# A change to a kernel

A Trainium2 kernel in raw Bass. Each change is traced through the code before it is run; then its result is given, and at the end why.

## The inputs

From the reference program:

~~~python
D_MODEL = 1024
BATCH = 1
SEQ = 256
DEPTH = 2
HEAD_DIM = 64
A_HEADS = 8
B_HEADS = 8
M_HEADS = 4
M_HEAD_DIM = 128
BRANCH_WIDTH = 512
N_BRANCH = 3
MOBA_BLOCK = 256
MOBA_TOPK = 3
IDX_HEADS = 8
IDX_DIM = 64
IDX_TOPK_MAX = 256
N_MEM = 256
ROPE_THETA = 500000.0
ROT_FRACTION = 4
Q_BLOCK = 128
RMS_EPS = 1e-6
IN_WIDTHS = (
    BRANCH_WIDTH, BRANCH_WIDTH, BRANCH_WIDTH, BRANCH_WIDTH,
    BRANCH_WIDTH, BRANCH_WIDTH, BRANCH_WIDTH, BRANCH_WIDTH,
    IDX_HEADS * IDX_DIM, IDX_DIM, IDX_HEADS,
    BRANCH_WIDTH, BRANCH_WIDTH,
    N_BRANCH * D_MODEL,
)
IN_COLS = sum(IN_WIDTHS)
GLA_HEADS = 4
GLA_WIDTH = GLA_HEADS * HEAD_DIM
GLA_GATE_RANK = 16
GLA_TAU = 16.0
GLA_CHUNK = 64
RWKV_HEADS = 4
RWKV_WIDTH = RWKV_HEADS * HEAD_DIM
RWKV_DECAY_RANK = 64
RWKV_ICLR_RANK = 64
RWKV_VRES_RANK = 32
RWKV_GATE_RANK = 160
RWKV_GN_EPS = 64e-5
NSA_HEADS = 8
NSA_KV_HEADS = 2
NSA_WIDTH = NSA_HEADS * HEAD_DIM
NSA_KV_WIDTH = NSA_KV_HEADS * HEAD_DIM
NSA_CMP_BLOCK = 32
def setup_inputs(seed=0):
    out = dict(first_inputs(seed))
    for name, value in second_inputs(seed + 1).items():
        if name != "x":
            out[name + "_2"] = value
    return out
def setup_inputs(seed=0):
    import zlib
    import numpy as np
    out = dict(_drawn_inputs(seed))
    spreads = {}
    factors = {'norm_g': 3.803,
     'mem_norm_g': 8.0,
     'final_g': 2.699,
     'gla_w_a2_2': 3.524,
     'gla_b_a_2': 8.0,
     'gla_ln_w_2': 7.358,
     'gla_ln_b_2': 8.0,
     'rwkv_mu_vres_2': 3.957,
     'rwkv_w2_2': 8.0,
     'rwkv_a0_2': 8.0,
     'rwkv_v0_2': 8.0,
     'rwkv_k_k_2': 40.163,
     'rwkv_k_a_2': 6.683,
     'rwkv_ln_w_2': 8.0,
     'rwkv_ln_b_2': 33.752,
     'nsa_pos_k_2': 64.0,
     'nsa_pos_v_2': 47.053}
    for name, (base, spread) in spreads.items():
        noise = np.random.default_rng([zlib.crc32(name.encode()), seed]).standard_normal(out[name].shape)
        drawn = base * np.exp(spread * noise) if base else spread * noise
        out[name] = jnp.asarray(drawn.astype(out[name].dtype))
    for name, factor in factors.items():
        out[name] = (out[name] * factor).astype(out[name].dtype)
    return out
~~~

## The kernel

This version passes the check below. Parts that the changes do not touch are left out, as marked.

~~~python
from contextlib import ExitStack
import numpy as np
import concourse.bass as bass
from concourse import mybir
P = 128
F32 = mybir.dt.float32
F32R = mybir.dt.float32r
ALU = mybir.AluOpType
ACT = mybir.ActivationFunctionType
AX_X = mybir.AxisListType.X
D = 1024
S = 256
NT = S // P
# ... lines 14 to 17 left out
HD = 64
# ... lines 19 to 32 left out
class Count:
    def __init__(self, ctx, nc, name):
        self.sem = ctx.enter_context(nc.semaphore(name))
        ctx.sems.append(self.sem)
        self.n = 0
class Scope(ExitStack):
    def __init__(self):
        super().__init__()
        self.sems = []
class Lane:
    def __init__(self, ctx, nc, eng, name):
        self.eng = eng
        self.chain = Count(ctx, nc, name)
        self.open = {}
    def done(self, ins, signal=None):
        c = signal or self.chain
        ins.then_inc(c.sem, 1)
        c.n += 1
        self.open[c] = c.n
# ... lines 52 to 55 left out
class Weights:
    def __init__(self, ctx, nc, chip, banks, name, steps, plain=(), shared={}):
        self.shared = shared
        self.nc, self.chip, self.banks = nc, chip, banks
        self.items, self.first, self.last = [], {}, {}
        self.kth, self.split_items, used = {}, [], 0
        for s, parts, last_use in steps:
            self.first[s] = len(self.items)
            for n, (src, nk, w) in enumerate(parts):
                i = len(self.items)
                final = n == len(parts) - 1 and last_use is not None
                used += not final
                self.items.append((src, nk, w, (self.sums(s)[0], last_use) if final else used))
                if s not in plain:
                    self.kth[i] = len(self.split_items)
                    self.split_items.append(i)
            self.last[s] = len(self.items) - 1
        self.landed = [Count(ctx, nc, f"{name}_landed{i}") for i in range(RAW)]
        self.hi_ready, self.lo_ready, self.used = (Count(ctx, nc, f"{name}_{n}") for n in ("high_ready", "low_ready", "used"))
        self.to_split = 0
# ... lines 76 to 90 left out
    def load(self, sp, l, start, stop):
        for i in range(start, stop):
            src, nk, w, _ = self.items[i]
# ... lines 94 to 99 left out
            sp.dma_start(self.raw(i)[:, 0:nk, 0:w], src(l)).then_inc(self.landed[i % RAW].sem, 16)
    def high(self, act, upto):
        while self.to_split < len(self.items) and self.to_split <= upto:
# ... lines 103 to 110 left out
            self.nc.scalar.copy(self.part(i, 0)[:, 0:nk, 0:w], self.raw(i)[:, 0:nk, 0:w]).then_inc(self.hi_ready.sem, 1)
    def low(self, pool):
        for k, i in enumerate(self.split_items):
            _, nk, w, _ = self.items[i]
            pool.wait_ge(self.hi_ready.sem, k + 1)
            self.nc.gpsimd.tensor_tensor(self.part(i, 1)[:, 0:nk, 0:w], self.raw(i)[:, 0:nk, 0:w],
                                         self.part(i, 0)[:, 0:nk, 0:w], ALU.subtract).then_inc(self.lo_ready.sem, 1)
    def multiply(self, pe, s, n, hi, lo, tiles=range(NT), parts_in=None):
        banks, name, k0, opens, closes = self.sums(s)
        i = self.first[s] + n
        _, nk, w, _ = self.items[i]
# ... lines 122 to 125 left out
        products = [(c, a, lo_w) for c in range(nk) for a, lo_w in ((hi, 0), (lo, 0), (hi, 1))]
        if parts_in is not None:
            products = [(c, a, lo_w) for a, lo_w in ((hi, 0), (hi, 1), (lo, 0)) for c in range(nk)]
        elif early:
            products.sort(key=lambda p: p[2])
        for t in tiles:
# ... lines 132 to 136 left out
            for p, (c, a, lo_w) in enumerate(products):
                if early and t == tiles[0] and p == (2 * nk if parts_in is None else nk):
                    pe.wait_ge(self.lo_ready.sem, self.kth[i] + 1)
                if parts_in is not None and t == tiles[0] and p == 2 * nk:
# ... lines 141 to 147 left out
class Banks:
    def __init__(self, ctx, nc, name, aps, uses):
        self.aps = aps
        self.at = {u: i for i, u in enumerate(uses)}
        assert len(self.at) == len(uses)
        self.filled = Count(ctx, nc, name + "_filled")
        self.emptied = [Count(ctx, nc, f"{name}_emptied{i}") for i in range(len(aps))]
# ... lines 155 to 180 left out
    def empty(self, lane, ins, use):
        i, n = self.at[use], len(self.aps)
        c = self.emptied[i % n]
        c.n = i // n
        lane.done(ins, c)
class Places:
    def __init__(self, ctx, nc):
        self.ctx, self.nc, self.offset = ctx, nc, {}
    def __call__(self, name, shape):
        self.offset[name] = -(-self.nc.sbuf_base // 32) * 32
        return self.ctx.enter_context(self.nc.sbuf_tensor(name, shape, F32))
    def over(self, name, place, shape, skip=0):
        return self.nc.alloc_sbuf_tensor_at(name, shape, F32R, offset=self.offset[place] + 4 * skip)
def close_layer(nc, sems):
    nc.all_engine_barrier()
    engines = (nc.gpsimd, nc.sync, nc.scalar, nc.vector, nc.tensor)
# ... lines 197 to 202 stand in the diff
            return ctx.enter_context(nc.sbuf_tensor(name, shape, dtype))
        self.x = sb("x", [P, NT, D])
        self.xT = sb("xT", [P, KC, S], F32R)
        self.raw = sb("raw", [P, RAW, 2, HALF])
        self.parts = sb("parts", [P, SPLIT, 2, 2, HALF], F32R)
        self.ident = sb("ident", [P, P])
        self.cbias = sb("cbias", [P, NT, S])
        self.ps = ctx.enter_context(nc.psum_tensor("ps", [P, 8, HALF], F32))
    def bank(self, i):
        return self.ps[:, i, :]
def first_prologue(nc, chip, A):
    with Scope() as ctx:
        c_in, m_in = Count(ctx, nc, "consts_in"), Count(ctx, nc, "memory_in")
        raw = ctx.enter_context(nc.sbuf_tensor("mem_raw", [P, NT, D], F32))
        junk = ctx.enter_context(nc.sbuf_tensor("mem_junk", [P, D], F32))
# ... lines 218 to 224 stand in the diff
            sp.dma_start(chip.ident[:], A["ident"]).then_inc(m_in.sem, 16)
            for dst, src in ((chip.x, A["x"].rearrange("b (t p) d -> p (b t) d", p=P)), (chip.cbias, A["cbias"]),
                             (chip.rope1, A["rope1"])):
                sp.dma_start(dst[:], src).then_inc(c_in.sem, 16)
            sp.wait_ge(c_in.sem, 48)
        @block.scalar
        def _(act):
            lane = Lane(ctx, nc, act, "act0")
            act.wait_ge(m_in.sem, 32)
            for t in range(NT):
                lane.done(nc.scalar.activation(junk[:], raw[:, t, :], ACT.Square, accum_out=ss[:, 0, t:t + 1]), sq)
# ... lines 236 to 238 left out
        @block.vector
        def _(dve):
            lane = Lane(ctx, nc, dve, "dve0")
            dve.wait_ge(sq.sem, 2)
            lane.done(nc.vector.tensor_scalar(ss[:, 1, :], ss[:, 0, :], 1.0 / D, RMS_EPS, ALU.mult, ALU.add), sc)
# ... lines 244 to 253 left out
        @block.tensor
        def _(pe):
            pe.wait_ge(sc.sem, 3)
            for i in range(KC // 2):
                b = tp.fill(pe, ("mem", i))
                for c in range(2):
                    for t in range(NT):
                        ins = pe.transpose(b[:, c * S + t * P:c * S + t * P + P],
                                           raw[:, t, (2 * i + c) * P:(2 * i + c + 1) * P], chip.ident[:])
                tp.full(ins)
IDX = [("i", t, g) for t in range(NT) for g in range(2)]
ATT = ([("a", t, g) for t in range(NT) for g in range(2)] + [("m", t, 0) for t in range(NT)]
# ... lines 266 to 268 left out
def nkeys(kind, t):
    return S if kind == "m" else P * (t + 1)
def first_layers(nc, chip, A, layers=DEPTH):
    ctx = Scope()
    with ctx:
        sb = Places(ctx, nc)
        H = sb("H", [P, NT, IN1])
        H_lo = sb.over("H_low", "H", [P, NT, IN1])
        M = sb("M", [P, NT, D])
        M_lo = sb.over("M_low", "M", [P, NT, D])
        QKT = sb("QKT", [P, 5, 4, S])
        ysT = sb.over("ysT", "QKT", [P, 12, S])
# ... lines 281 to 285 left out
        sm = sb("sm", [P, 2, 4, S])
        PT = sb("PT", [P, 2, NT, 4, P])
        mn_hi = sb.over("mn_high", "sm", [P, KC, S])
        mn_lo = sb.over("mn_low", "PT", [P, KC, S])
# ... lines 290 to 296 left out
        nmx = sb("nmx", [P, len(ATT), 4])
        den = sb("den", [P, len(ATT), 4])
        rden = sb("rden", [P, len(ATT), 4])
        up = sm[:, 0, 0:2, :].rearrange("p a s -> p (a s)")
# ... lines 301 to 319 left out
        TP = Banks(ctx, nc, "tp", [chip.bank(2), chip.bank(3)], tp_uses)
# ... lines 321 to 329 left out
        sc_full, sc_read = Count(ctx, nc, "scores_full"), Count(ctx, nc, "scores_read")
        relu_ok, relu_used = Count(ctx, nc, "relu_ready"), Count(ctx, nc, "relu_used")
        mx_ok, p_ok = Count(ctx, nc, "max_ready"), Count(ctx, nc, "p_ready")
        pt_full, pt_ok = Count(ctx, nc, "pT_full"), Count(ctx, nc, "pT_ready")
# ... lines 334 to 338 left out
        scb = chip.ps[:, 4:6, :].rearrange("p a (b n) -> p (a b) n", b=2)
        ptb = chip.ps[:, 6:8, :]
        def smv(a, j):
            kind, t, g = ATT[a]
            return sm[:, a % 2, j, 0:nkeys(kind, t)]
        def turned(b, n=2):
            return b[:, 0:n * S].rearrange("p (c t) -> p c t", c=n)
        with nc.Fori(0, layers) as l:
# ... lines 347 to 362 left out
            with nc.Block() as block:
# ... lines 364 to 371 left out
                def _(pe):
# ... lines 373 to 392 left out
                    def scores(n):
                        kind, t, g = GROUPS1[n]
                        if n >= 1:
                            pe.wait_ge(sc_read.sem, n)
                        for s in (0, 2, 1, 3):
                            j = HEAD[s]
                            h = 4 * g + j
                            nk = S if kind == "i" else nkeys(kind, t)
# ... lines 401 to 406 left out
                    def turn_p(a):
                        kind, t, g = ATT[a]
# ... lines 409 to 415 left out
                        ins.then_inc(pt_full.sem, 1)
                    def values(a):
                        kind, t, g = ATT[a]
# ... lines 419 to 487 left out
                def _(act):
                    lane = act_lane
                    for t in range(NT):
                        lane.done(nc.scalar.activation(H[:, 0, t * D:(t + 1) * D], x[:, t, :], ACT.Square,
                                                       accum_out=st[:, 0, t:t + 1]), h_sq)
# ... lines 493 to 517 left out
                    for k in range(max(len(late_parts), len(GROUPS1) + 2)):
# ... lines 519 to 535 left out
                        if 0 <= a - 1 < len(ATT):
                            kind, t, g = ATT[a - 1]
                            nk = nkeys(kind, t) // P
                            act.wait_ge(pt_full.sem, a)
# ... lines 540 to 543 left out
                        if k < len(IDX):
# ... lines 545 to 547 left out
                            lane.done(nc.scalar.activation(sm[:, k % 2], scb, ACT.Relu,
                                                           scale=float(HD) ** -0.5), sc_read)
                        elif a < len(ATT):
                            act.wait_ge(mx_ok.sem, a + 1)
                            for j in range(4):
                                lane.done(nc.scalar.activation(smv(a, j), smv(a, j), ACT.Exp, bias=nmx[:, a, j:j + 1],
                                                               accum_out=den[:, a, j:j + 1]),
# ... lines 555 to 572 left out
                def _(dve):
# ... lines 574 to 606 left out
                    def rope(c0, nh):
                        X = H[:, :, c0:c0 + nh * HD].rearrange("p t (h d) -> p t h d", d=HD)
# ... lines 609 to 640 left out
                    def top(t):
                        nk = P * (t + 1)
# ... lines 643 to 652 left out
                    def output(a):
                        kind, t, g = ATT[a]
# ... lines 655 to 664 left out
                    for k in range(len(GROUPS1) + 2):
                        a = k - len(IDX)
                        if k < len(IDX):
                            _, t, g = IDX[k]
                            dve.wait_ge(sc_read.sem, k + 1)
# ... lines 670 to 676 left out
                        elif a < len(ATT):
                            kind, t, g = ATT[a]
                            nk = nkeys(kind, t)
                            dve.wait_ge(sc_full.sem, k + 1)
                            if a >= 2:
                                dve.wait_ge(pt_full.sem, a - 1)
# ... lines 683 to 685 left out
                            else:
                                bias = (chip.cbias if kind == "a" else bbias)[:, t, 0:nk].unsqueeze(1).to_broadcast([P, 4, nk])
# ... lines 688 to 691 left out
                            lane.done(v.tensor_reduce(nmx[:, a, :], s_, AX_X, ALU.max,
                                                      negate=True), mx_ok)
# ... lines 694 to 705 left out
                    for i in range(6):
# ... lines 707 to 710 left out
                        TP.empty(lane, v.tensor_tensor(H_lo[:, :, c0:c0 + 256].rearrange("p t (c n) -> p c t n", c=2),
                                                       turned(b).rearrange("p c (t n) -> p c t n", t=NT),
# ... lines 713 to 715 left out
                    def m_low(h):
                        for i in (2 * h, 2 * h + 1):
                            b = TP.read(dve, ("m", i))
                            dve.wait_ge(m_hi.sem, i + 1)
                            TP.empty(lane, v.tensor_tensor(M_lo[:, :, 2 * i * P:(2 * i + 2) * P].rearrange("p t (c n) -> p c t n", c=2),
                                                           turned(b).rearrange("p c (t n) -> p c t n", t=NT),
                                                           hT[:, 2 * i:2 * i + 2, :].rearrange("p c (t n) -> p c t n", t=NT),
                                                           ALU.subtract), ("m", i))
                    for s in steps:
# ... lines 725 to 727 left out
                        for t in range(NT):
# ... lines 729 to 733 left out
                            else:
# ... lines 735 to 737 left out
                                lane.done(v.tensor_tensor(dst, dst, up, ALU.add), m_ok if n == 2 else None)
# ... lines 739 to 741 left out
                    for h in range(2):
                        for t in range(NT):
                            b = PJ.read(dve, (("out", h), t))
                            xs = x[:, t, h * HALF:(h + 1) * HALF]
                            PJ.empty(lane, v.tensor_tensor(xs, b[:, :], xs, ALU.add), (("out", h), t))
# ... lines 747 to 765 left out
RWKV_GN_EPS = 64e-5
NC = 15
GROUPS2 = [(k, t, g) for k in "swc" for t in range(NT) for g in range(2)]
def second_prologue(nc, chip, A):
    with Scope() as ctx:
        c_in, g_in = Count(ctx, nc, "consts2_in"), Count(ctx, nc, "final_gain_in")
        s_sq, s_ms, s_rt, s_rs = (Count(ctx, nc, n) for n in ("fin_squares", "fin_mean", "fin_root", "fin_scaled"))
        fg = ctx.enter_context(nc.sbuf_tensor("final_gain", [P, D], F32))
        junk = ctx.enter_context(nc.sbuf_tensor("fin_junk", [P, D], F32))
        ss = ctx.enter_context(nc.sbuf_tensor("fin_ss", [P, 3, NT], F32))
        block = ctx.enter_context(nc.Block())
        @block.sync
        def _(sp):
            sp.dma_start(fg[:], A["final_g"].partition_broadcast(P)).then_inc(g_in.sem, 16)
            for dst, src in ((chip.rope2, A["rope2"]), (chip.cmpb, A["cmpb"]),
                             (chip.rowv, A["rowv"]), (chip.ones, A["ones"]), (chip.masks, A["masks"]), (chip.reset, A["reset"])):
                sp.dma_start(dst[:], src).then_inc(c_in.sem, 16)
            sp.wait_ge(c_in.sem, 96)
        @block.scalar
        def _(act):
            lane = Lane(ctx, nc, act, "act_f")
            for t in range(NT):
                lane.done(nc.scalar.activation(junk[:], chip.x[:, t, :], ACT.Square, accum_out=ss[:, 0, t:t + 1]), s_sq)
                lane.settle()
            act.wait_ge(s_ms.sem, 1)
            lane.done(nc.scalar.activation(ss[:, 2, :], ss[:, 1, :], ACT.Sqrt), s_rt)
        @block.vector
        def _(dve):
            lane = Lane(ctx, nc, dve, "dve_f")
            lane.done(nc.vector.memset(chip.vfirst[:, :, :], 0.0))
            dve.wait_ge(s_sq.sem, NT)
            lane.done(nc.vector.tensor_scalar(ss[:, 1, :], ss[:, 0, :], 1.0 / D, RMS_EPS, ALU.mult, ALU.add), s_ms)
            dve.wait_ge(s_rt.sem, 1)
            lane.done(nc.vector.reciprocal(ss[:, 0, :], ss[:, 2, :]))
            dve.wait_ge(g_in.sem, 16)
            lane.settle()
            for t in range(NT):
                lane.done(nc.vector.scalar_tensor_tensor(out=chip.x[:, t, :], in0=chip.x[:, t, :], scalar=ss[:, 0, t:t + 1],
                                                         in1=fg[:, :], op0=ALU.mult, op1=ALU.mult), s_rs)
            lane.settle()
def second_layers(nc, chip, A, layers=DEPTH):
    ctx = Scope()
    with ctx:
        sb = Places(ctx, nc)
        x, xT, masks = chip.x, chip.xT, chip.masks
        H = sb("H2", [P, NT, IN2])
        H_lo = sb.over("H2_low", "H2", [P, NT, IN2])
# ... lines 813 to 836 left out
        SP = sb("SP", [P, 4, P])
# ... lines 838 to 851 left out
        nmx = sb("nmx2", [P, len(GROUPS2), 4])
        den = sb("den2", [P, len(GROUPS2), 4])
# ... lines 854 to 858 left out
        def carve(part, shape):
            n = int(np.prod(shape))
# ... lines 861 to 863 left out
            names = "abcd"[:len(shape)]
            return arena[:, o:o + n].rearrange(f"p ({' '.join(names)}) -> p {' '.join(names)}", **dict(zip(names, shape)))
        qT = carve("nsa", [4, S])
        KT = carve("nsa", [8, S])
        sm = carve("nsa", [2, 4, S])
# ... lines 869 to 874 left out
        x_lo = sb.over("x_low", "arena", [P, KC, S])
        x1_lo = sb.over("x1_low", "FT", [P, KC, S])
        carve("ffn", [FC, S])
        aT = sb.over("aT", "arena", [P, FC, S])
# ... lines 879 to 921 left out
        TP = Banks(ctx, nc, "tp2", [chip.bank(2), chip.bank(3)], tp)
# ... lines 923 to 930 left out
        scb = chip.ps[:, 4:6, :].rearrange("p a (b n) -> p (a b) n", b=2)
        ptb = chip.ps[:, 6:8, :]
        ev = {}
        def E(name):
            if name not in ev:
                ev[name] = Count(ctx, nc, "e_" + name)
            return ev[name]
# ... lines 938 to 940 left out
        def turned(b, n=2):
            return b[:, 0:n * S].rearrange("p (c t) -> p c t", c=n)
        def both(b):
            return b[:, :].rearrange("p (c t) -> p c t", c=2)
        def keys(g):
            return P * (GROUPS2[g][1] + 1) if GROUPS2[g][0] != "c" else P
        with nc.Fori(0, layers) as l:
          with nc.Block() as block:
# ... lines 949 to 961 left out
            def _(pe):
# ... lines 963 to 1031 left out
                def hidden():
                    b = TP.fill(pe, ("hd",))
                    pe.wait_ge(E("gelu").sem, 1)
                    for n in range(4):
                        ins = pe.transpose(b[:, n * 2 * NC:(n + 1) * 2 * NC], ge[0][0:2 * NC, n // 2, (n % 2) * P:(n % 2) * P + P],
                                           chip.ident[0:2 * NC, 0:2 * NC])
# ... lines 1038 to 1044 left out
                    b = TP.fill(pe, ("vc",))
                    for g in range(2):
                        for f in range(2):
                            ins = pe.matmul(b[:, g * HD:(g + 1) * HD], HID[:, 1, f, g * P:(g + 1) * P], w2v[:, f, :],
                                            start=(f == 0), stop=(f == 1))
                    TP.full(ins)
                def scores(a):
                    kind, t, g = GROUPS2[a]
                    if a >= 1:
                        pe.wait_ge(E("sc_read").sem, a)
                    if kind == "c":
                        TP.drained(pe, ("vc",))
                    for s in (0, 2, 1, 3):
                        h = 4 * g + HEAD[s]
                        r = slice(64 * (h % 2), 64 * (h % 2) + 64)
                        k = {"s": KT[r, g], "w": KT[r, 2 + g], "c": kcT[r, g]}[kind]
                        ins = pe.matmul(scb[:, s, 0:keys(a)], qT[r, h // 2, t * P:(t + 1) * P], k[:, 0:keys(a)],
                                        start=True, stop=True)
                    ins.then_inc(E("sc_full").sem, 1)
                def turn_p(a):
                    pe.wait_ge(E("p").sem, a + 1)
                    if a >= 1:
                        pe.wait_ge(E("pt").sem, a)
                    for kt in range(keys(a) // P):
                        for s in range(4):
                            ins = pe.transpose(ptb[:, kt, s * P:(s + 1) * P], sm[:, a % 2, s, kt * P:(kt + 1) * P], chip.ident[:])
                    ins.then_inc(E("pt_full").sem, 1)
                def values(a):
                    kind, t, g = GROUPS2[a]
                    b = TP.fill(pe, ("o", a))
                    pe.wait_ge(E("pt").sem, a + 1)
                    n = keys(a) // P
                    for s in range(4):
                        for kt in range(n):
                            v = vcp[:, g, :] if kind == "c" else H[:, kt, {"s": NVS, "w": NVW}[kind] + g * HD:][:, 0:HD]
# ... lines 1080 to 1254 left out
            @block.scalar
            def _(act):
                lane = act_lane
                sc = nc.scalar
                for i in range(4):
                    b = TP.read(act, ("x", i))
                    lane.done(sc.copy(xT[:, 2 * i:2 * i + 2, :], turned(b)), E("x_high"))
# ... lines 1262 to 1267 left out
                def take_in(j):
                    for t in range(NT):
                        b = PJ.read(act, (("in", j), t))
                        c0, w = cols[j]
                        PJ.empty(lane, sc.copy(H[:, t, c0:c0 + w], b[:, 0:w]), (("in", j), t))
# ... lines 1273 to 1275 left out
                for i in range(9):
                    b = TP.read(act, ("f", i))
                    n = len(WIN[2 * i:2 * i + 2])
                    TP.empty(lane, sc.activation(FT[:, 2 * i:2 * i + n, :], turned(b, n), ACT.Copy,
                                                 scale=0.125 if i == 0 else 1.0), ("f", i))
# ... lines 1281 to 1286 left out
                for c in range(2):
                    ins = sc.activation(BON[:, c, :], b[:, c * S:(c + 1) * S], ACT.Sigmoid, bias=vec[:, V_V0 + c:V_V0 + c + 1])
                    lane.done(ins) if c == 0 else TP.empty(lane, ins, ("mv",))
                b = TP.read(act, ("mw",))
                for c in range(2):
                    ins = sc.activation(LD[:, 2 + c, :], b[:, c * S:(c + 1) * S], ACT.Sigmoid, bias=vec[:, V_W0 + c:V_W0 + c + 1])
                    lane.done(ins) if c == 0 else TP.empty(lane, ins, ("mw",))
                b = TP.read(act, ("ma",))
                for c in range(2):
                    ins = sc.activation(IC[:, c, :], b[:, c * S:(c + 1) * S], ACT.Sigmoid, bias=vec[:, V_A0 + c:V_A0 + c + 1])
                    lane.done(ins) if c == 0 else TP.empty(lane, ins, ("ma",))
                b = TP.read(act, ("mg",))
                TP.empty(lane, sc.copy(GT[:, :, :], both(b)), ("mg",))
                lane.done(sc.activation(EN[:, :, :], FT[:, F_GG:F_GG + 2, :], ACT.Sigmoid), E("gg_sig"))
                for j in range(MIXED + 1, len(cols)):
                    pace(("in", j), lambda: take_in(j))
                for i in range(2):
                    b = TP.read(act, ("q", i))
                    TP.empty(lane, sc.copy(qT[:, 2 * i:2 * i + 2, :], turned(b)), ("q", i))
                act.wait_ge(E("az").sem, 1)
                lane.done(sc.activation(GQt[:, :, :], GQt[:, :, :], ACT.Exp, scale=-1.0))
                lane.settle()
                lane.done(sc.activation(GQt[:, :, :], GQt[:, :, :], ACT.Ln, bias=1.0), E("lnz"))
                for i in range(4):
                    b = TP.read(act, ("d", i))
                    TP.empty(lane, sc.copy(KT[:, 2 * i:2 * i + 2, :], turned(b)), ("d", i))
                lane.settle()
                lane.done(sc.activation(gate[:, :, :], H[:, :, NGT:NGT + 24], ACT.Sigmoid), E("gate"))
                G = len(GROUPS2)
                for a in range(G + 1):
                    if a == 0:
                        act.wait_ge(E("cum").sem, 1)
                        lane.done(sc.activation(EP[:, :, :], CUM[:, :, :], ACT.Exp), E("exps"))
                        lane.done(sc.activation(EE[:, :, :], EE[:, :, :], ACT.Exp), E("exps"))
                    if a == 1:
                        lane.done(sc.activation(EN[:, :, :], CUM[:, 2:4, :], ACT.Exp, scale=-1.0), E("exps"))
                        lane.done(sc.activation(EM[:, :, :], EM[:, :, :], ACT.Exp), E("exps"))
                    if a == 6:
                        act.wait_ge(E("ge_in").sem, 1)
                        lane.done(sc.activation(ge[2][0:2 * NC], ge[1][0:2 * NC], ACT.Sigmoid, scale=2.0 * 0.7978845608028654), E("ge_sig"))
# ... lines 1327 to 1329 left out
                    if a >= 1:
                        act.wait_ge(E("pt_full").sem, a)
                        if a - 1 >= 2:
                            act.wait_ge(TP.filled.sem, TP.at[("o", a - 3)] + 1)
                        n = keys(a - 1) // P
                        lane.done(sc.copy(PT[:, (a - 1) % 2, 0:n, :], ptb[:, 0:n, :]), E("pt"))
                    if a < G:
                        act.wait_ge(E("mx").sem, a + 1)
                        for s in range(4):
                            p = sm[:, a % 2, s, 0:keys(a)]
                            lane.done(sc.activation(p, p, ACT.Exp, bias=nmx[:, a, s:s + 1], accum_out=den[:, a, s:s + 1]),
                                      E("p") if s == 3 else None)
                for n in range(LEVELS):
                    act.wait_ge(E("pd").sem, n + 1)
                    lane.done(sc.activation(PN[:, n % 2], PN[:, n % 2], ACT.Exp), E("pe"))
                for use, dst in ((("kp", 0), KPt[:, 0]), (("kp", 1), KPt[:, 1]), (("ba", 0), BAt[:, 0]), (("ba", 1), BAt[:, 1]),
                                 (("vt",), VT)):
                    b = TP.read(act, use)
                    TP.empty(lane, sc.copy(dst, both(b) if use == ("vt",) else b[:, :]), use)
                b = TP.read(act, ("W",))
                TP.empty(lane, sc.copy(Wb[:, :, :].rearrange("p u d -> p (u d)"), b[:, :]), ("W",))
                for n in range(1, LEVELS):
                    for par in range(2):
# ... lines 1353 to 1355 left out
                        LB.empty(lane, sc.copy(UU[:, 4 * par:4 * par + 4, :], b), ("U", n, par))
                b = TP.read(act, ("Q",))
                TP.empty(lane, sc.copy(Qb[:, :, :].rearrange("p u d -> p (u d)"), b[:, :]), ("Q",))
                for par in range(2):
                    r = slice(64 * par, 64 * par + 64)
                    b = LB.read(act, ("P", par))
                    LB.empty(lane, sc.copy(PTf[r, :, :].rearrange("p c s -> p (c s)"), b[r, :, :].rearrange("p u n -> p (u n)")), ("P", par))
                for k, n in enumerate(("ln1_w_2", "ln1_b_2", "ln2_w_2", "ln2_b_2")):
                    act.dma_start(ln[:, k, :], A[n][l].partition_broadcast(P)).then_inc(E("ln_in").sem, 16)
                for i in range(2):
                    b = TP.read(act, ("n", i))
                    lane.done(sc.copy(OT[:, 4 + 2 * i:6 + 2 * i, :], turned(b)), E("n_high"))
                W.high(act, W.first[("out_nsa", 0)] + SPLIT - 1)
                for i in range(4):
                    r = slice(64 * (i % 2), 64 * (i % 2) + 64)
                    b = TP.read(act, ("I", i))
                    TP.empty(lane, sc.copy(Y[r, i // 2, :], b[r, :]), ("I", i))
# ... lines 1373 to 1378 left out
                for t in range(NT):
                    b = TP.read(act, ("y", t))
                    for c in range(4):
                        ins = sc.activation(VAL[:, c, t * P:(t + 1) * P], b[:, c * P:(c + 1) * P], ACT.Identity,
                                            scale=vec[:, V_LNW + c:V_LNW + c + 1], bias=vec[:, V_LNB + c:V_LNB + c + 1])
                        lane.done(ins) if c < 3 else TP.empty(lane, ins, ("y", t))
                    W.high(act, W.first[("out_mix", 1)] + t)
                for k in range(2):
# ... lines 1387 to 1390 left out
                    def x1_high(t):
                        for i in range(2):
                            b = TP.read(act, ("x1", t, i))
                            lane.done(sc.copy(xT[:, 4 * i:4 * i + 4, t * P:(t + 1) * P], b.rearrange("p (c n) -> p c n", c=4)),
# ... lines 1395 to 1402 left out
                    if k == 0:
                        x1_high(1)
                        def turned_acts(j):
                            c0, w = fcols[j]
                            for i in range(c0 // 256, (c0 + w) // 256):
                                b = TP.read(act, ("a", i))
                                lane.done(sc.copy(aT[:, 2 * i:2 * i + 2, :], turned(b)), E("a_high"))
# ... lines 1410 to 1426 left out
            def _(dve):
# ... lines 1428 to 1438 left out
                def stt(out, a, s, b, o0, o1, e=None, settle=True):
                    if settle:
                        lane.settle()
                    lane.done(v.scalar_tensor_tensor(out=out, in0=a, scalar=s, in1=b, op0=o0, op1=o1), e)
# ... lines 1443 to 1516 left out
                for kv in range(2):
                    for g in range(2):
                        for hf in range(2):
# ... lines 1520 to 1523 left out
                            tt(BLK[r, kv, :, g * NC:(g + 1) * NC], src, posT[r, kv, :].unsqueeze(2).to_broadcast([64, 16, NC]),
                               ALU.add, E("blk") if last else None, settle=last)
                def output(a):
                    kind, t, g = GROUPS2[a]
# ... lines 1528 to 1530 left out
                    gt = gate[:, t, :].rearrange("p (g a b k) -> p g b a k", g=2, a=2, b=2)[:, g, :, :, "csw".index(kind)]
                    lane.settle()
                    lane.done(v.reciprocal(fac[:, a, :], den[:, a, :]))
                    tt(f, f, gt, ALU.mult)
                    if kind == "c":
# ... lines 1536 to 1538 left out
                    out = dst if kind == "s" else part_out
                    TP.empty(lane, v.tensor_tensor(out.rearrange("p (a b d) -> p b a d", a=2, b=2),
                                                   b[:, 0:256].rearrange("p (b a d) -> p b a d", a=2, b=2),
                                                   f.unsqueeze(3).to_broadcast([P, 2, 2, HD]), ALU.mult), ("o", a))
                    if kind != "s":
                        tt(dst, dst, part_out, ALU.add)
# ... lines 1545 to 1556 left out
                def keys_mixed():
                    for c in range(2):
                        ts(BB[:, c, :], IC[:, c, :], 1.0, vec[:, V_KA + c:V_KA + c + 1], ALU.subtract, ALU.mult, settle=False)
                    stt(Kn, BB[:, :, :], 1.0, Kn, ALU.add, ALU.mult)
                blocks = slice(0, 2 * NC)
                def gelu_in():
# ... lines 1563 to 1566 left out
                    ts(ge[1][blocks], ge[1][blocks], 0.044715, 1.0, ALU.mult, ALU.add)
# ... lines 1568 to 1577 left out
                def bonus():
                    for c in range(2):
                        stt(TM2[:, c, :], FT[:, F_R + c, :], vec[:, V_RK + c:V_RK + c + 1], FT[:, F_K + c, :], ALU.mult, ALU.mult,
# ... lines 1581 to 1587 left out
                def from_the_start_1():
                    tt(GQt[:, :, :], FT[:, F_GQ:F_GQ + 2, :], EP[:, 0:2, :], ALU.mult)
                    stt(KK[:, :, :], KK[:, :, :], -1.0, EM[:, :, :], ALU.mult, ALU.mult)
# ... lines 1591 to 1597 left out
                dve.wait_ge(E("gate").sem, 1)
                for k in range(G + 2):
                    if k == 7:
                        hidden()
                    if k < G:
                        kind, t, g = GROUPS2[k]
                        nk = keys(k)
                        dve.wait_ge(E("sc_full").sem, k + 1)
                        if k >= 2:
                            dve.wait_ge(E("pt_full").sem, k - 1)
                        p = sm[:, k % 2, :, 0:nk]
                        bias = (chip.cmpb if kind == "c" else chip.cbias)[:, t, 0:nk].unsqueeze(1).to_broadcast([P, 4, nk])
                        stt(p, scb[:, :, 0:nk], 0.125, bias, ALU.mult, ALU.add, E("sc_read"))
                        lane.settle()
                        lane.done(v.tensor_reduce(nmx[:, k, :], p, AX_X, ALU.max, negate=True), E("mx"))
                    if k == 7:
                        compressed()
                    if k - 2 >= 0:
                        output(k - 2)
                    if k in with_group:
                        with_group[k]()
                def mask(m):
                    return masks[:, m, :].unsqueeze(1).to_broadcast([P, 8, P])
# ... lines 1621 to 1628 left out
                def decays(n):
                    w = 1 << n
                    pn, cu, _, _ = parts(n)
                    mid = cu[:, :, 0, w - 1:w].to_broadcast([P, S // w, w])
# ... lines 1633 to 1656 left out
                tt(TT[:, :, :], BT[:, :, :], chip.ident[:].unsqueeze(1).to_broadcast([P, 8, P]), ALU.add, E("tt1"))
                for n in range(LEVELS):
# ... lines 1659 to 1661 left out
                    for par in range(2):
                        four = slice(4 * par, 4 * par + 4)
                        if n < LEVELS - 1:
                            b = LB.read(dve, ("X", n, par))
                            lane.settle()
                            LB.empty(lane, v.tensor_tensor(T_[:, four, :], b, T_[:, four, :] if n else
                                                           chip.ident[:].unsqueeze(1).to_broadcast([P, 4, P]), ALU.add), ("X", n, par))
                        if n:
                            b = LB.read(dve, ("XT", n, par))
                            lane.settle()
                            LB.empty(lane, v.tensor_tensor(TT[:, four, :], b, TT[:, four, :], ALU.add), ("XT", n, par))
# ... lines 1673 to 1681 left out
                def centre(t):
# ... lines 1683 to 1685 left out
                    TP.empty(lane, v.tensor_tensor(Y[:, t, :], b[:, :], Y[:, t, :], ALU.add), ("Y", t))
                    yv, _, mean, _, _ = norm(t)
                    lane.settle()
                    lane.done(v.tensor_reduce(mean, yv, AX_X, ALU.add))
                    ts(mean, mean, 1.0 / HD, None, ALU.mult)
                    tt(yv, yv, mean.unsqueeze(2).to_broadcast([P, 8, HD]), ALU.subtract)
                def scale(t):
# ... lines 1693 to 1799 left out
def layout(inputs):
# ... lines 1801 to 1804 left out
    a["ident"] = np.eye(P, dtype=np.float32)
    tok = np.arange(S).reshape(NT, P).T
    a["cbias"] = np.where(np.arange(S)[None, None, :] <= tok[:, :, None], 0.0, NEG).astype(np.float32)
    def rope(theta, half):
        inv = np.float32(theta) ** (-np.arange(half, dtype=np.float32) / np.float32(half))
# ... lines 1810 to 1814 left out
    def at(v, size, off):
        out = np.zeros((DEPTH, size), np.float32)
        out[:, off:off + v.shape[1]] = v
# ... lines 1818 to 1826 left out
    def rows(v, off):
        out = np.zeros((DEPTH, P, S), np.float32)
        out[:, off:off + v.shape[1]] = v
# ... lines 1830 to 1842 left out
    a["cmpb"] = np.where(ok, 0.0, NEG).astype(np.float32)
# ... lines 1844 to 1852 left out
USED = ["x", "mem", "vec1", "w_in", "w_mem_kv", "w_branch", "w_out", "ident", "cbias", "rope1", "final_g", "rope2", "vec2",
        "smallw", "pos", "nsa_wk1_2", "nsa_wk2_2", "nsa_wv1_2", "nsa_wv2_2", "w_in_2", "w_out_2", "ffn_w_gate_2", "ffn_w_up_2",
        "ffn_w_down_2", "ln1_w_2", "ln1_b_2", "ln2_w_2", "ln2_b_2", "cmpb", "rowv", "ones", "masks", "reset"]
def build(nc, A, out, first=DEPTH, second=DEPTH):
    with ExitStack() as ctx:
        chip = Chip(ctx, nc)
        with ExitStack() as c1:
            chip.memT = c1.enter_context(nc.sbuf_tensor("memT", [P, KC, S], F32))
            chip.rope1 = c1.enter_context(nc.sbuf_tensor("rope1s", [P, NT, 2, 16], F32))
            first_prologue(nc, chip, A)
            first_layers(nc, chip, A, first)
        def sb(name, shape):
            return ctx.enter_context(nc.sbuf_tensor(name, shape, F32))
        chip.vfirst = sb("vfirst", [P, 2, S])
        chip.rope2 = sb("rope2s", [P, NT, 2, HD])
        chip.cmpb = sb("cmpb", [P, NT, P])
        chip.rowv = sb("rowv", [P, NT])
        chip.ones = sb("ones", [P, P])
        chip.masks = sb("masks", [P, 9, P])
        chip.reset = sb("reset", [P, S])
        second_prologue(nc, chip, A)
        second_layers(nc, chip, A, second)
        with Scope() as c3:
            done = Count(c3, nc, "out_written")
            with nc.Block() as block:
                @block.sync
# ... lines 1879 to 1881 left out
def kernel(**inputs):
# ... lines 1883 to 1886 left out
    A = {n: nc.dram_tensor("in_" + n, a.shape, F32, kind="ExternalInput").ap() for n, a in arrays.items()}
    out = nc.dram_tensor("out", (S, D), F32, kind="ExternalOutput").ap()
# ... lines 1889 to 1891 left out
~~~

## The check

Each version is built for the chip and then run in the instruction-level simulator with its race detector on. The run must end, and the outputs must be finite and agree with the reference within bounds. A version can fail by a data race, a semaphore race, a deadlock, NaN or inf, wrong values, a read of memory that it has not written, or a refusal by the build. The simulator fills memory that was never written with NaN and refuses most reads of bytes that still belong to an earlier tile.

## Change 1, to the kernel above

~~~diff
--- before.py
+++ after.py
@@ -197,6 +197,19 @@
     for i, s in enumerate(sems):
         engines[i % len(engines)].sem_clear(s)
     nc.all_engine_barrier()
+class Engines:
+    def __init__(self, nc):
+        self.nc = nc
+    def sync(self, program):
+        program(self.nc.sync)
+    def scalar(self, program):
+        program(self.nc.scalar)
+    def vector(self, program):
+        program(self.nc.vector)
+    def tensor(self, program):
+        program(self.nc.tensor)
+    def gpsimd(self, program):
+        program(self.nc.gpsimd)
 class Chip:
     def __init__(self, ctx, nc):
         def sb(name, shape, dtype=F32):
@@ -218,7 +231,7 @@
         ss = ctx.enter_context(nc.sbuf_tensor("mem_ss", [P, 3, NT], F32))
         tp = Banks(ctx, nc, "ptp", [chip.bank(2), chip.bank(3)], [("mem", i) for i in range(KC // 2)])
         sq, rt, sc = (Count(ctx, nc, n) for n in ("mem_squares", "mem_root", "mem_scaled"))
-        block = ctx.enter_context(nc.Block())
+        block = Engines(nc)
         @block.sync
         def _(sp):
             sp.dma_start(raw[:], A["mem"].rearrange("b (t p) d -> p (b t) d", p=P)).then_inc(m_in.sem, 16)
~~~

### Trace

1. Diff, in order.
   - Hunk 1 adds a class `Engines`. Its `sync`, `scalar`, `vector`, `tensor` and `gpsimd` methods each call the decorated program at once with the matching engine of `nc`. It touches no buffer, bank or semaphore.
   - Hunk 2 is in `first_prologue`: `block = ctx.enter_context(nc.Block())` becomes `block = Engines(nc)`. The buffers concerned are `mem_raw`, `mem_junk`, `mem_ss`, `chip.x`, `chip.ident`, `chip.cbias`, `chip.rope1`, `chip.memT` and PSUM banks 2 and 3. The semaphores are `consts_in`, `memory_in`, `mem_squares`, `mem_root`, `mem_scaled`, `act0`, `dve0` and those of `ptp`.

2. Does the new class issue the programs correctly? `@block.sync` calls `program(self.nc.sync)` and binds `_` to None, which nobody uses. The programs are traced in the order sync, scalar, vector, tensor, each onto its own engine's stream. Bodies that say `nc.scalar.activation` or `nc.vector.tensor_scalar` reach the same engines as before. There is no Python-side order trouble: `Banks` reads such as `TP.read` use counts from `self.at`, fixed at construction. No new operand appears.

3. Is the inside of the prologue still ordered? ACT waits `m_in.sem` for 32, which is two DMAs of 16 each, the full sum of both. Only `raw` and `ident` add to it, so all 32 increments mean both have landed. Each of the NT = 2 squares adds 1 to `sq`, and DVE waits for 2. PE waits `sc.sem` for 3: one from the mean step, the others from lines left out. PE reads `raw` and `chip.ident`. The `ident` data is covered through the chain ACT (`m_in` 32) to `sq` to DVE to `sc`. None of these waits depended on the block, so the inside holds.

4. What left with the block? The context manager was entered after the buffers, and its exit was the joining point of the five engines before the buffers were released. The evidence is in the printed consumer code. SP alone executes `sp.wait_ge(c_in.sem, 48)`, and no other printed program waits for `c_in`. Yet the next phase uses `x`, `cbias` and `rope1` on ACT and DVE. In the passing version SP's wait can protect ACT's first read of `x` only if SP meets ACT at the block's end. `Engines` has no exit and issues no barrier.

5. First consumer of `chip.x`. In `first_layers` the ACT program begins with `lane = act_lane`, then for t = 0 `nc.scalar.activation(H[:, 0, t * D:(t + 1) * D], x[:, t, :], ACT.Square, ...)`. No wait stands between the start of the program and this read. Values at that moment: ACT has seen `m_in` = 32 and, for its square root, the DVE mean. It has never looked at `consts_in`. The `x` DMA is issued third on SP, after `raw` and `ident`. Could queue order cover it? The Trainium skill's DMA page says DMAs through one queue or engine are not ordered in completion and that only the full semaphore count shows that data has landed. So `m_in` = 32 says nothing about `x`. For t = 1 the read is of `x[:, 1, :]`.

6. Second place: reuse of `mem_raw`. `raw` is [128, 2, 1024] fp32, 8192 bytes per partition, allocated right after `memT` and `rope1`. At the end of `first_prologue` the scope releases it. `first_layers` then allocates `H` first, at the same base rounded up to 32 bytes, with `H` larger than `raw`. ACT's first square writes `H[:, 0, 0:1024]`, bytes 0 to 4095 of that place, which is `raw[:, 0, :]`; t = 1 writes the next 4096 bytes of `H`'s row 0, over `raw[:, 1, :]`.

7. Are the old readers finished by then? PE reads `raw[:, t, (2i+c)*128 ...]` for i = 0 to 3. Trip i = 0 reads columns 0 to 255, i = 2 reads columns 512 to 767, and i = 3 reads columns 768 to 1023, for both t. PE starts only at `sc` = 3, which comes after ACT's root, since the scaling needs it. ACT's remaining lines 236 to 238 are left out: three lines, of which a settle, a wait and the Sqrt would mirror `second_prologue`. A drain of the four `mem` banks by ACT is not visible. If ACT ends with the root, DVE's scaling and PE's sixteen transposes all still touch `raw` while ACT writes `H`. This race rests partly on left-out lines; step 5 does not.

8. Other first accesses. `chip.cbias` is read on DVE through `chip.cbias[:, t, 0:nk]` much later, after score waits, and is likely landed; no printed wait on `c_in` stands in DVE's own program. `rope1` stands the same way. `memT` is consumed on DVE, and its producer is in the left-out lines.

9. Could something between the two phases restore the join? `build` calls `first_prologue` and then `first_layers` directly. `Places` and `over` only allocate. `Count` only creates semaphores. `with nc.Fori(0, layers) as l:` opens the loop, lines 347 to 362 are left out, and `with nc.Block()` follows. The explicit `nc.all_engine_barrier()` calls in `close_layer` belong to a layer's end. The printed lines show no barrier at loop entry, and whether the loop or block emits one on entry is not printed. A barrier there would close steps 5 to 7, and it remains the only way out.

10. Semaphores: the prologue's counts return to the allocator while other engines may still wait on them. If a number is reused, an increment could meet an old wait. Whether numbers are reused or cleared is not printed, so this is weaker than the memory fault.

11. A deadlock is unlikely because every wait keeps its increments. Space does not change. The unordered pair of the `x` DMA write and ACT's read is met by the race detector. Forecast: a data race at the handover from prologue to first layer, on `x` or on the `mem_raw`/`H` bytes, unless an unprinted entry barrier closes it.

Verdict before the run: it fails with a data race (chance of passing: 24 in 100).

### Result

The version failed with a data race.

~~~text
RaceCondition: Single-core race (core 0)
READ(x) without proper synchronization with prior op WRITE(x) that updates consts_in to 16, but this READ only waited on consts_in >= 0. The prior op is SDMA packets on HWDGE queue of SP (qSPDynamicHW) engines 0,1,2,3,4,5,6,7,8,9,10,11,12,13,14,15 (#2 on engine 0).
Prior Instruction I-51 :  SP DMACopy out=[dt.float32@x_set:[[2048, 128], [1024, 2], [1, 1024]]] in=[dt.float32@in_x_set:[[1024, 128], [131072, 2], [1, 1024]]] queue=qSPDynamicHW mode=Copy oob_is_err=True cce_op=AluOpType.bypass single_packet=False ant_dge_precooked=True  update:S[consts_in]+=16
Current Instruction I-2690 : ACT Activation out=[dt.float32@H_set:[[17552, 128], [1, 1024]], dt.float32@st_set:[[6, 128], [1, 1]]] in=[dt.float32@x_set:[[2048, 128], [1, 1024]], 0, 1, 0] func=ActivationFunctionType.Square  update:S[h_squares]++1
~~~

## Why change 1 failed

Another version passed the same check. Against the failing version (the hunks that bear on the fault; 8 others are left out):

~~~diff
--- before.py
+++ after.py
@@ -197,22 +197,12 @@
     for i, s in enumerate(sems):
         engines[i % len(engines)].sem_clear(s)
     nc.all_engine_barrier()
-class Engines:
-    def __init__(self, nc):
-        self.nc = nc
-    def sync(self, program):
-        program(self.nc.sync)
-    def scalar(self, program):
-        program(self.nc.scalar)
-    def vector(self, program):
-        program(self.nc.vector)
-    def tensor(self, program):
-        program(self.nc.tensor)
-    def gpsimd(self, program):
-        program(self.nc.gpsimd)
 class Chip:
     def __init__(self, ctx, nc):
+        place = Places(ctx, nc)
         def sb(name, shape, dtype=F32):
+            if dtype == F32:
+                return place(name, shape)
             return ctx.enter_context(nc.sbuf_tensor(name, shape, dtype))
         self.x = sb("x", [P, NT, D])
         self.xT = sb("xT", [P, KC, S], F32R)
@@ -231,7 +222,7 @@
         ss = ctx.enter_context(nc.sbuf_tensor("mem_ss", [P, 3, NT], F32))
         tp = Banks(ctx, nc, "ptp", [chip.bank(2), chip.bank(3)], [("mem", i) for i in range(KC // 2)])
         sq, rt, sc = (Count(ctx, nc, n) for n in ("mem_squares", "mem_root", "mem_scaled"))
-        block = Engines(nc)
+        block = ctx.enter_context(nc.Block())
         @block.sync
         def _(sp):
             sp.dma_start(raw[:], A["mem"].rearrange("b (t p) d -> p (b t) d", p=P)).then_inc(m_in.sem, 16)
~~~

The block's end was the only thing that carried SP's `sp.wait_ge(c_in.sem, 48)` to ACT before its first read of `x`. Change 1 replaced `ctx.enter_context(nc.Block())` with `Engines(nc)`, which only calls each program and joins nothing. Only SP then waits on `consts_in`. The DMA that writes `x` (I-51) adds 16 to it, and ACT never looks at it. ACT's prologue waits `m_in` for 32, which covers `raw` and `ident` only. It then reaches the first Square of `first_layers`, reading `x[:, t, :]` for t = 0 (I-2690). The message says this read "only waited on consts_in >= 0". The loop entry therefore supplied no ordering that the checker accepts.

The message names the missing wait on `consts_in`, and the DMA page gives the rule behind it. Two DMAs on one queue are not ordered in completion, and only the full count shows that the data has landed, which is 48 for the three DMAs that share `consts_in`. The landing of `raw` and `ident` thus says nothing about `x`.

In the repair, `block = ctx.enter_context(nc.Block())` returns and `Engines` goes. This restores the join and cures the fault. That the block's exit joins the engines is inferred from the paired results, since its code is not printed. A chip could be harmed too: ACT may square bytes of `x` that have not landed. Not run on a chip.

The trace in hindsight. The forecast was right. Step 5 decided it: ACT reads `x` with no wait on `c_in`, exactly the reported pair. Step 7 is false in "the four `mem` banks": `ptp` has two banks, 2 and 3, with four uses. The result settles step 9's doubt: nothing at loop or block entry ordered this read. Steps 6 and 7 named a second fault, `H` written over `mem_raw`. It is likely real but rests on left-out ACT lines and is not in the message. The passing version has the block join back, so it lacks this fault. Step 8's `cbias` and `rope1` doubts and step 10's semaphore doubt rested on unprinted lines and stay untested.

To carry over. When a block whose end joins the engines is removed, list every wait that a single engine makes for the others, such as SP's wait on a DMA count, and check the first reader of that data on each other engine in the next phase.
